# A change to a kernel

A Trainium2 kernel in raw Bass. Each change is traced through the code before it is run; then its result is given, and at the end why.

## The inputs

From the reference program:

~~~python
D_MODEL = 1024
BATCH = 1
SEQ = 512
DEPTH = 2
GRID_W = 64
CTX_LEN = 256
N_MIXERS = 2
N_CONV_LAYERS = (DEPTH + 1) // 2
N_ATTN_LAYERS = DEPTH // 2
CONV_WIDTH = 31
HEAD_DIM = 64
N_HEADS = D_MODEL // HEAD_DIM
N_KV_HEADS = N_HEADS // 4
GQA_GROUP = N_HEADS // N_KV_HEADS
QKV_DIM = (N_HEADS + 2 * N_KV_HEADS) * HEAD_DIM
WINDOW = 128
BLOCK = 128
ROPE_BASE = 10000.0
D_FF = 2816
FFN_CONV_WIDTH = 3
EPS = 1e-6
NEG = -1e30
DEPTH_2 = 1
MIX_WIDTH = D_MODEL
ATTN_HEADS = 6
ATTN_KV_HEADS = 2
ATTN_GROUP = ATTN_HEADS // ATTN_KV_HEADS
ATTN_WIDTH = ATTN_HEADS * HEAD_DIM
ATTN_KV_WIDTH = ATTN_KV_HEADS * HEAD_DIM
BLOCK_Q = 128
N_BUCKETS = 32
MAX_EXACT = N_BUCKETS // 2
MAX_DISTANCE = WINDOW
RWKV_HEADS = 6
RWKV_HEAD_DIM = 64
RWKV_WIDTH = RWKV_HEADS * RWKV_HEAD_DIM
D_DECAY_LORA = 32
D_AAA_LORA = 32
D_MV_LORA = 16
D_GATE_LORA = 64
RWKV_SHIFT_COLS = 3 * RWKV_WIDTH + D_DECAY_LORA + D_AAA_LORA + D_GATE_LORA
MEM_TOKENS = 256
MEM_HEADS = 4
CONV_WIDTH_2 = 3
def setup_inputs(seed=0):
    out = dict(first_inputs(seed))
    for name, value in second_inputs(seed + 1).items():
        if name != "x":
            out[name + "_2"] = value
    return out
def setup_inputs(seed=0):
    import zlib
    import numpy as np
    out = dict(_drawn_inputs(seed))
    spreads = {}
    factors = {'norm1_g': 3.09,
     'conv_b_pw1': 8.0,
     'conv_b_dw': 4.605,
     'conv_ln_g': 2.749,
     'conv_ln_b': 7.936,
     'conv_b_pw2': 4.519,
     'attn_sink': 64.0,
     'ffn_b_dw': 4.151,
     'attn_q_norm_2': 5.678,
     'attn_k_norm_2': 5.225,
     'attn_sinks_2': 41.488,
     'rwkv_w2_2': 8.394,
     'rwkv_k_k_2': 26.946,
     'rwkv_ln_b_2': 33.91,
     'mem_norm_g_2': 6.989,
     'mem_q_norm_2': 8.0,
     'mem_k_norm_2': 8.0,
     'conv_b_2': 11.91,
     'rel_bias_2': 4.381,
     'rwkv_a2_2': 3.026,
     'rwkv_k_a_2': 4.545,
     'rwkv_ln_w_2': 6.387,
     'ffn_norm_g_2': 2.743}
    for name, (base, spread) in spreads.items():
        noise = np.random.default_rng([zlib.crc32(name.encode()), seed]).standard_normal(out[name].shape)
        drawn = base * np.exp(spread * noise) if base else spread * noise
        out[name] = jnp.asarray(drawn.astype(out[name].dtype))
    for name, factor in factors.items():
        out[name] = (out[name] * factor).astype(out[name].dtype)
    return out
~~~

## The kernel

This version passes the check below. Parts that the changes do not touch are left out, as marked.

~~~python
from contextlib import ExitStack
import concourse.bass as bass
from concourse import mybir
import numpy as np
P = 128
D = 1024
KD = D // P
SEQ = 512
CTX = 256
TOK = SEQ + CTX
DFF = 2816
FT = DFF // P
# ... lines 13 to 32 left out
def done(n):
    return n + LEAD
# ... lines 35 to 58 left out
Q0, ROWS_OF, _q = {}, {}, 0
ROWS_AT = []
for _name, _chunks, _rows in STREAMS:
    Q0[_name], ROWS_OF[_name] = _q, _rows
# ... lines 63 to 71 left out
def constants():
# ... lines 73 to 93 left out
    before = np.where(k >= q, 0.0, NEG).astype(np.float32)
    after = np.where(k <= q, 0.0, NEG).astype(np.float32)
    first = np.concatenate([rot, low, high, cos, sin, before, after], 1)
# ... lines 97 to 143 left out
        self.raw = at("raw", r_raw, [2, HALF * P])
        self.w_hi = at("w_hi", r_whi, [2, HALF * P], F32R)
        r_wlo = region(2 * w)
        self.w_lo = at("w_lo", r_wlo, [2, HALF * P], F32R)
# ... lines 148 to 290 left out
    def sem(self, name, counting=True):
        return self.ctx.enter_context(self.nc.semaphore(name))
# ... lines 293 to 312 left out
def build_in(nc, ctx, A, out, stop):
    M = Program(nc, ctx, A)
    sem = M.sem
# ... lines 316 to 320 left out
    s_ada = [sem(f"s_ada{i}", False) for i in range(ADA_FIRST)]
    s_mod = [sem(f"s_mod{i}", False) for i in range(4)]
    s_modt = sem("s_modt", False)
    s_ring = [sem(f"s_ring{i}", False) for i in range(4)]
    s_kf = sem("s_kf", False)
    s_mem = sem("s_mem", False)
# ... lines 327 to 332 stand in the diff
    start_t = sem("start_t")
    start_c = sem("start_c")
    zero_ready = sem("zero_ready")
    sc_ready = sem("sc_ready")
    mod_rows = sem("mod_rows")
    mod_t = sem("mod_t")
    mod_ready = sem("mod_ready")
    sq_ready = sem("sq_ready")
    sq_used = sem("sq_used")
    stat_ready = sem("stat_ready")
    rms_ready = sem("rms_ready")
    rstd_ready = sem("rstd_ready")
    t_ready = sem("t_ready")
    y_ready = sem("y_ready")
    x_ready = sem("x_ready")
    h_ready = sem("h_ready")
    half_tile = sem("half_tile")
    half_h = sem("half_h")
    half_stat = sem("half_stat")
    half_sd = sem("half_sd")
    half_rt = sem("half_rt")
    half_back = sem("half_back")
    half_t = sem("half_t")
    half_y = sem("half_y")
    half_x = sem("half_x")
# ... lines 358 to 361 left out
    v_ready = sem("v_ready")
    tap_done = sem("tap_done")
# ... lines 364 to 366 left out
    cv_cent = sem("cv_cent")
# ... lines 368 to 370 left out
    ln_rt = sem("ln_rt")
# ... lines 372 to 402 left out
    order = ["start", "ada", "n10", "pw1", "ln", "pw2", "n20", "ffn0", "n11", "qkv", "attn", "wo",
             "n21", "ffn1", "final", "mix", "w_in", "mixers", "w_out", "ffn2_norm", "ffn2"]
    if stop:
        order = order[:order.index(stop) + 1]
    streams_of = {"pw1": ["pw1"], "pw2": ["pw2"], "qkv": ["qkv"], "wo": ["wo"],
# ... lines 408 to 414 left out
    w_src = {"pw1": rows(A["conv_w_pw1"][0], 8), "pw2": rows(A["conv_w_pw2"][0], 8),
             "qkv": rows(A["attn_w_qkv"][0], 8), "wo": rows(A["attn_w_o"][0], 8),
# ... lines 417 to 432 left out
    def load_stream(sp, name):
        K, q0 = ROWS_OF[name], Q0[name]
        n, full = N_CHUNKS[name], N_CHUNKS[name] // 4
        def one(it, u):
            slot = (q0 + u) % 2
            c = column(name, it, u)
            if not isinstance(c, int):
                c = sp.snap(c)
            sp.wait_ge(lo_ready, done(q0 + 4 * it + u - 1))
            sp.dma_start(M.raw[:, slot, 0:K * P].rearrange("p (k c) -> p k c", c=P),
                         w_src[name][:, :, bass.ds(c, P)]).then_inc(s_raw[slot], 16)
        if full >= 2 and name not in ("qkv", "w_in"):
# ... lines 445 to 449 left out
        for i in range(4 * full, n):
            if name == "qkv" and i == 2:
                sp.wait_ge(tile_done, done(Q0["qkv"]))
# ... lines 453 to 456 left out
    def low_stream(pool, name, first=0, last=None):
        K, q0 = ROWS_OF[name], Q0[name]
        n, full = N_CHUNKS[name], N_CHUNKS[name] // 4
        def one(it, u):
            slot = (q0 + u) % 2
            pool.wait_ge(hi_ready, done(q0 + 4 * it + u + 1))
            pool.tensor_tensor(M.w_lo[:, slot, 0:K * P], M.raw[:, slot, 0:K * P],
                               M.w_hi[:, slot, 0:K * P].bitcast(F32), ALU.subtract).then_inc(lo_ready, 1)
        if last is not None:
            for i in range(first, last):
                one(i // 4, i % 4)
            return
        if full >= 2:
            with pool.Fori(0, full) as it:
                for u in range(4):
                    one(it, u)
        else:
            full = 0
# ... lines 475 to 484 stand in the diff
            pool.tensor_tensor(M.w_lo[:, slot, 0:K * P], M.raw[:, slot, 0:K * P],
                               M.w_hi[:, slot, 0:K * P].bitcast(F32), ALU.subtract).then_inc(lo_ready, 1)
    def high(act, name, it, u):
        q0 = Q0[name]
        if isinstance(it, int):
            q = q0 + 4 * it + u + 2
            if q >= q_end:
                return
            K = ROWS_AT[q]
        else:
            K = ROWS_OF[name]
        slot = (q0 + u) % 2
        act.wait_ge(s_raw[slot], raw_count(q0, it, u + 2))
        act.wait_ge(tile_done, done(q0 + 4 * it + u + 1))
        act.activation(M.w_hi[:, slot, 0:K * P], M.raw[:, slot, 0:K * P], ACT.Copy).then_inc(hi_ready, 1)
    def high_first(act):
        for q in range(min(2, q_end)):
            act.wait_ge(s_raw[q], 16)
            act.activation(M.w_hi[:, q, 0:ROWS_AT[q] * P], M.raw[:, q, 0:ROWS_AT[q] * P], ACT.Copy)\
                .then_inc(hi_ready, 1)
# ... lines 505 to 510 left out
    def tile_products(pe, name, u, t0, tn, k, at=None, ends=None):
        K, q0 = ROWS_OF[name], Q0[name]
        slot, pair = (q0 + u) % 2, PW1_PAIR[u] if name == "pw1" else (q0 + u) % 4
        hi, lo = moved(name)
        wh = M.w_hi[:, slot, k * P:(k + 1) * P]
        wl = M.w_lo[:, slot, k * P:(k + 1) * P]
        at = t0 if at is None else at
        o = M.pair(pair, at, at + tn)
        first, last = ends or (k == 0, k == K - 1)
        pe.matmul(o, wh, hi[:, k, t0:t0 + tn], start=first, stop=False)
        pe.matmul(o, wh, lo[:, k, t0:t0 + tn], start=False, stop=False)
        return pe.matmul(o, wl, hi[:, k, t0:t0 + tn], start=False, stop=last)
    def chunk_start(pe, name, it, u):
        q0 = Q0[name]
        pe.wait_ge(lo_ready, done(q0 + 4 * it + u + 1))
        if name == "pw1" and u % 2 == 0:
            pe.wait_ge(gate_ready, done(2 * it + u // 2))
        else:
            pe.wait_ge(evac, done(q0 + 4 * it + u - 3))
    def products(pe, name, it, u, segs, from_g=0):
        chunk_start(pe, name, it, u)
        for n, (t0, tn) in enumerate(segs):
            for k in range(ROWS_OF[name]):
                if from_g and n == 0 and u == 0 and isinstance(it, int) and it == 0:
                    pe.wait_ge(g_ready, done(from_g - HALF + k + 1))
                mm = tile_products(pe, name, u, t0, tn, k)
        mm.then_inc(tile_done, 1)
    LAG = 3
    def first_two(pe, name, segs, norm, between=None):
        for step in range(KD + LAG):
            for u, k in ((0, step), (1, step - LAG)):
                if not 0 <= k < KD:
                    continue
                if k == 0:
                    chunk_start(pe, name, 0, u)
                if u == 0 and isinstance(norm, Deferred):
                    pe.wait_ge(norm.x, done(k + 1))
                elif u == 0:
                    pe.wait_ge(x_ready, done(8 * NN[norm] + k + 1))
                for t0, tn in segs:
                    mm = tile_products(pe, name, u, t0, tn, k)
                if k == KD - 1:
# ... lines 553 to 579 stand in the diff
        for m, part in ((6, 0), (7, 0), (6, 1), (7, 1)):
            t0, t1 = PARTS[norm][part]
            if part == 0:
                chunk_start(pe, name, 1, m - 4)
            for k in range(ROWS_OF[name]):
                if (m, part) == (7, 1) and k == at[0]:
# ... lines 586 to 588 left out
                mm = tile_products(pe, name, m - 4, t0, t1 - t0, k, part_cols(norm, part)[0])
            mm.then_inc(tile_done if part else half_tile, 1)
# ... lines 591 to 602 left out
    def first_two_down(pe, name, segs, from_g):
        for u, ks in ((0, range(0, HALF - 1)), (1, range(0, 5)), (0, (HALF - 1,)), (1, range(5, HALF))):
            if ks[0] == 0:
                chunk_start(pe, name, 0, u)
            for k in ks:
                if u == 0:
                    pe.wait_ge(g_ready, done(from_g - HALF + k + 1))
                for t0, tn in segs:
                    mm = tile_products(pe, name, u, t0, tn, k)
            if ks[-1] == HALF - 1:
                mm.then_inc(tile_done, 1)
    def stream_pe(pe, name, segs_of, from_g=0, norm=None, between=None):
        woven = norm or name in ("down00", "down01")
        if norm in SPLIT:
            first_two_halves(pe, name, norm, 2)
        elif norm:
            first_two(pe, name, segs_of(0, 0), norm, between)
        elif woven:
            first_two_down(pe, name, segs_of(0, 0), from_g)
        for it, u in peeled_chunks(pe, N_CHUNKS[name]) if woven else chunks(pe, N_CHUNKS[name]):
            if woven and isinstance(it, int) and it == 0 and u < 2:
                continue
            if name in EARLY and isinstance(it, int) and 4 * it + u >= 6:
                continue
# ... lines 627 to 629 left out
    def start_sp(sp):
        sp.dma_start(M.kb[:, :], A["k_base"]).then_inc(s_kb, 16)
        sp.wait_ge(zero_ready, done(1))
        for name, r in PARAM_ROWS:
            src = A[name]
            if name.endswith("norm_2") and r == 1:
# ... lines 636 to 639 left out
                continue
# ... lines 641 to 668 left out
    def pw1_sp(sp):
        def w(i):
# ... lines 671 to 673 left out
            if i >= 2:
                sp.wait_ge(lo_ready, done(q0 + i - 1))
            c = column("pw1", i // 4, i % 4)
            sp.dma_start(M.raw[:, (q0 + i) % 2, 0:KD * P].rearrange("p (k c) -> p k c", c=P),
# ... lines 678 to 688 left out
        sp.wait_ge(x_ready, done(8))
# ... lines 690 to 787 left out
    def mods_back_act(act):
        for i in range(4):
            act.wait_ge(s_mod[i], 64 * written(MOD_GROUPS + i))
        act.wait_ge(v_ready, done(7))
# ... lines 792 to 794 left out
    def taps_pe(pe, j):
        pe.wait_ge(v_ready, done(j + 1))
# ... lines 797 to 803 left out
    def pw1_pe(pe):
# ... lines 805 to 810 left out
        first, second, third = pairs_of(0)
# ... lines 812 to 836 left out
    def ada_dve(dve):
# ... lines 838 to 841 left out
        dve.drain().then_inc(mod_ready, 1)
    def ada_rest_dve(dve):
# ... lines 844 to 853 left out
        dve.drain().then_inc(mod_ready, 1)
# ... lines 855 to 867 left out
    def norm_source(eng, name, k):
        if name == "ln":
            eng.wait_ge(cv_cent, done(k + 1))
# ... lines 871 to 878 left out
    def norm_pe(pe, name):
        i, pair, w = NN[name], norm_pair(name), NORM_W[name]
        pe.wait_ge(evac, done(NORM_Q[name]))
        pe.wait_ge(sq_used, done(7 * i + 7))
        for t0, tn in (BOTH if w == TOK else LAT):
# ... lines 884 to 886 left out
    SPLIT = ["n20", "n11", "n21"]
# ... lines 888 to 894 left out
        t0, t1 = PARTS[norm][part]
# ... lines 896 to 899 left out
        part = PIECES[n][1]
        return (0, NORM_W[name]) if part is None else PARTS[name][part]
    def wait_h(eng, name, k, part):
        if part == 0 and k >= 6:
            eng.wait_ge(half_h, done(2 * SPLIT.index(name) + k - 5))
        else:
            eng.wait_ge(h_ready, done(H[NORM_H[name]] - 8 + k + 1))
    def square_act(act, name, n):
        before = sums_before(name)
        t0, t1 = piece_cols(name, n)
# ... lines 910 to 915 left out
        if n == 0:
            act.wait_ge(x_ready, done(8 * NN[name]))
# ... lines 918 to 921 left out
        if n >= 3:
            act.wait_ge(sq_used, done(before + n - 2))
        dst = M.n_sq[:, n % 2, t0:t1] if n else M.n_t[:, 0, t0:t1]
        act.activation(dst, src, ACT.Square).then_inc(sq_ready, 1)
    def add_square_dve(dve, name, n):
        if n == 0:
            return
        t0, t1 = piece_cols(name, n)
        dve.wait_ge(sq_ready, done(squares_before(name) + n + 1))
        if n > 1:
            dve.wait_ge(sq_used, done(sums_before(name) + n - 1))
        dve.tensor_tensor(M.n_t[:, 0, t0:t1], M.n_sq[:, n % 2, t0:t1], M.n_t[:, 0, t0:t1], ALU.add).then_inc(sq_used, 1)
    def half_sums(pe, norm, part):
        t0, t1 = PARTS[norm][part]
        nb, q = (t1 - t0) // P, NORM_Q[norm]
        pe.wait_ge(sq_used, done(sums_before(norm) + (7, 9)[part]))
        pe.wait_ge(evac, done(q - 3 + part))
# ... lines 939 to 944 left out
        t0, t1 = PARTS[norm][part]
        return M.gate[0:(t1 - t0) // P, which, SEQ + part * P:SEQ + (part + 1) * P]
    def half_root_act(act, norm, part):
        t0, t1 = PARTS[norm][part]
        nb, q = (t1 - t0) // P, NORM_Q[norm]
        act.wait_ge(half_stat, done(2 * SPLIT.index(norm) + part + 1))
        act.activation(half_row(norm, part, 1), M.pair((q + part) % 4, SEQ, SEQ + P)[0:nb, :], ACT.Sqrt, scale=1.0 / D,
                       bias=M.one[0:nb, 0:1]).then_inc(half_sd, 1)
    def half_root_dve(dve, norm, part):
        dve.wait_ge(half_sd, done(2 * SPLIT.index(norm) + part + 1))
        dve.reciprocal(half_row(norm, part, 0), half_row(norm, part, 1)).then_inc(half_rt, 1)
    def half_roots(pe, norm, part):
        t0, t1 = PARTS[norm][part]
        nb = (t1 - t0) // P
        at = part_cols(norm, part)[0]
        pe.wait_ge(half_rt, done(2 * SPLIT.index(norm) + part + 1))
        if part == 0:
            pe.wait_ge(half_h, done(2 * SPLIT.index(norm) + 1))
        else:
            pe.wait_ge(evac, done(NORM_Q[norm] - 1))
# ... lines 965 to 969 left out
        t0, t1 = PARTS[norm][0]
# ... lines 971 to 973 left out
    def half_times_dve(dve, norm, k):
        t0, t1 = PARTS[norm][0]
        ni = SPLIT.index(norm)
        a, b = part_cols(norm, 0)
        if k == 0:
            dve.wait_ge(half_back, done(2 * ni + 1))
        wait_h(dve, norm, k, 0)
        if k >= 2:
            dve.wait_ge(half_x, done(8 * ni + k - 1))
        dve.scalar_tensor_tensor(out=half_ps(norm, k), in0=M.h[:, k, t0:t1], scalar=half_scale(norm, 0, k)[0],
                                 in1=M.pair(norm_pair(norm), a, b), op0=ALU.mult, op1=ALU.mult).then_inc(half_t, 1)
    def half_low_dve(dve, norm, k):
        t0, t1 = PARTS[norm][0]
        ni = SPLIT.index(norm)
        dve.wait_ge(half_y, done(8 * ni + k + 1))
        dve.scalar_tensor_tensor(out=M.x_lo[:, k, t0:t1], in0=half_ps(norm, k), scalar=half_scale(norm, 0, k)[1],
                                 in1=M.x_hi[:, k, t0:t1].bitcast(F32), op0=ALU.add, op1=ALU.subtract).then_inc(half_x, 1)
    def half_high_act(act, norm, k):
        t0, t1 = PARTS[norm][0]
        act.wait_ge(half_t, done(8 * SPLIT.index(norm) + k + 1))
# ... lines 994 to 996 left out
        t0, t1 = PARTS[norm][1]
        return M.n_t[:, 1, t0:t1]
    def rest_tile(norm, k):
        t0, t1 = PARTS[norm][1]
        return M.n_y[:, k % 2, 0:t1 - t0]
    def rest_root_act(act, norm):
        act.wait_ge(half_back, done(2 * SPLIT.index(norm) + 2))
        a, b = part_cols(norm, 1)
        act.activation(rest_root(norm), M.pair(norm_pair(norm), a, b), ACT.Copy).then_inc(rest_r, 1)
    def rest_high_act(act, norm, k):
        t0, t1 = PARTS[norm][1]
        act.wait_ge(rest_t, done(8 * SPLIT.index(norm) + k + 1))
        if k >= 2:
            act.wait_ge(x_ready, done(8 * NN[norm] + k - 1))
        scale, shift = half_scale(norm, 1, k)
        act.activation(M.n_y[:, k % 2, t0:t1], rest_tile(norm, k), ACT.Identity, scale=scale, bias=shift)
        act.drain()
        act.activation(M.x_hi[:, k, t0:t1], M.n_y[:, k % 2, t0:t1], ACT.Copy).then_inc(rest_y, 1)
    def rest_pool(pool, norm):
        t0, t1 = PARTS[norm][1]
        ni = SPLIT.index(norm)
        def low(k):
            pool.wait_ge(rest_y, done(8 * ni + k + 1))
            pool.tensor_tensor(M.x_lo[:, k, t0:t1], M.n_y[:, k % 2, t0:t1], M.x_hi[:, k, t0:t1].bitcast(F32),
                               ALU.subtract).then_inc(x_ready, 1)
        pool.wait_ge(rest_r, done(ni + 1))
        for k in range(KD):
            wait_h(pool, norm, k, 1)
# ... lines 1025 to 1030 stand in the diff
        own(6)
        square_act(act, norm, 5)
        own(7)
        square_act(act, norm, 6)
        square_act(act, norm, 7)
        own(8)
# ... lines 1037 to 1042 left out
        half_high_act(act, norm, 1)
        half_root_act(act, norm, 1)
        high(act, stream, 1, 3)
        half_high_act(act, norm, 2)
        rest_root_act(act, norm)
        half_high_act(act, norm, 3)
# ... lines 1049 to 1055 stand in the diff
        own(6)
        add_square_dve(dve, norm, 5)
        own(7)
        add_square_dve(dve, norm, 6)
        add_square_dve(dve, norm, 7)
        own(8)
        half_root_dve(dve, norm, 0)
        add_square_dve(dve, norm, 8)
        for k in range(KD):
            half_times_dve(dve, norm, k)
            if k == 0:
                own(9)
                add_square_dve(dve, norm, 9)
                continue
# ... lines 1070 to 1108 left out
    def parts_act(act, X, k):
        t0, t1 = X.cols
        if X is MEMO:
            act.wait_ge(mem_ready, done(k + 1))
        else:
            act.wait_ge(h_ready, done(H["down11" if X is MIX else "w_out"] - 8 + k + 1))
        if k == 0 and X is FFN2:
            V_S.after(act, "lo3")
        elif k == 0:
            act.wait_ge(tile_done, done(Q0["down11"]))
# ... lines 1119 to 1126 left out
    def parts_dve(dve, X, k):
        t0, t1 = X.cols
        dve.wait_ge(X.high, done(k + 1))
        dve.scalar_tensor_tensor(out=X.lo[:, k, :], in0=M.h[:, k, t0:t1], scalar=X.gain(k),
                                 in1=X.hi[:, k, :].bitcast(F32), op0=ALU.mult, op1=ALU.subtract).then_inc(X.x, 1)
# ... lines 1132 to 1145 left out
    def memo_stats_pe(pe):
        pe.wait_ge(MEMO.sum, done(7))
        pe.wait_ge(evac, done(Q0["mem_kv"] - 1))
        pe.matmul(memo_ps(), ones, M.n_t[:, 0, SEQ:TOK], start=True, stop=True).then_inc(mix_stat, 1)
    def mix_stats_pe(pe):
        pe.wait_ge(MIX.sum, done(7))
        pe.wait_ge(mix_sd, done(1))
        pe.wait_ge(evac, done(Q0["w_in"]))
# ... lines 1154 to 1184 left out
    def norm_act(act, name):
# ... lines 1186 to 1197 left out
        if name == "n10":
# ... lines 1199 to 1201 left out
            act.wait_ge(mod_ready, done(1))
        for k in range(KD):
            act.wait_ge(t_ready, done(8 * i + k + 1))
            if k >= 2:
                act.wait_ge(x_ready, done(8 * i + k - 1))
            elif name != "ln":
                act.wait_ge(rstd_ready, done(i + (i < 2)))
# ... lines 1209 to 1215 left out
    def norm_dve(dve, name):
# ... lines 1217 to 1219 left out
        else:
# ... lines 1221 to 1224 left out
            dve.reciprocal(M.pair(pair, 0, w), M.n_y[:, 0, 0:w]).then_inc(rstd_ready, 1)
            dve.wait_ge(rstd_ready, done(i + (i < 2)))
        if name == "n10":
            ada_dve(dve)
        def low(k):
            dve.wait_ge(y_ready, done(8 * i + k + 1))
            dve.tensor_tensor(M.x_lo[:, k, 0:w], M.n_y[:, k % 2, 0:w], M.x_hi[:, k, 0:w].bitcast(F32),
                              ALU.subtract).then_inc(x_ready, 1)
        for k in range(KD):
            src = norm_source(dve, name, k)
            dve.tensor_tensor(M.n_t[:, k % 2, 0:w], M.pair(pair, 0, w), src, ALU.mult).then_inc(t_ready, 1)
# ... lines 1236 to 1238 left out
    def prime(eng, sems):
        for s_ in sems:
            eng.drain().then_inc(s_, LEAD)
# ... lines 1242 to 1257 left out
    def finish_pe(pe):
        pe.wait_ge(h_ready, done(H[h_count[order[-1]]]))
        pe.wait_ge(evac, done(q_end))
        pe.wait_ge(x_ready, done(8 * sum(st in NN for st in order)))
# ... lines 1262 to 1274 left out
    M.rows_out_t = rows_out
# ... lines 1276 to 1280 left out
    DVE_TAPS = TAPS - PE_TAPS - POOL_TAPS
    NEXT_AT = 12
    def pw1_dve(dve):
        q0 = Q0["pw1"]
        cw = COL["conv_w_dw"]
        def gated(j):
            dve.wait_ge(tile_done, done(q0 + 2 * j + 2))
# ... lines 1288 to 1292 left out
            ins.then_inc(v_ready, 1)
        dve.wait_ge(zero_ready, done(3))
        gated(0)
        for j in range(8):
            dve.wait_ge(v_ready, done(j + 1))
            dve.wait_ge(pe_taps, done(j + 1))
            for i in range(DVE_TAPS):
# ... lines 1300 to 1302 left out
                for n, (t0, t1, at) in enumerate(((0, SEQ, VLAT), (SEQ, TOK, VCTX))):
# ... lines 1304 to 1306 left out
                    step = (2 * DVE_TAPS + 1) * j + 2 * i + n
                    if i:
                        dve.wait_ge(tap_done, done(step - 1))
                    dve.scalar_tensor_tensor(out=o, in0=src, scalar=w, in1=o, op0=ALU.mult, op1=ALU.add)\
                        .then_inc(tap_done, 1)
            dve.wait_ge(tap_done, done((2 * DVE_TAPS + 1) * (j + 1) - 1))
            dve.wait_ge(pool_tap, done(SUMS * (j + 1)))
            dve.tensor_tensor(M.pair(j % 2), M.pc[:, j % 2, :], M.pair(j % 2), ALU.add).then_inc(tap_done, 1)
    SUMS = POOL_TAPS - 1
    def tap_act(act, j, n):
        m = SUMS * j + n - 1
        if n == 0:
            act.wait_ge(v_ready, done(j + 1))
            if j >= 2:
                act.wait_ge(tap_done, done((2 * DVE_TAPS + 1) * (j - 1)))
# ... lines 1322 to 1326 left out
        for t0, t1, at in ((0, SEQ, VLAT), (SEQ, TOK, VCTX)):
# ... lines 1328 to 1337 left out
    def pw1_act(act):
        groups = 0
        def sigmoid(j):
            act.wait_ge(tile_done, done(Q0["pw1"] + 2 * j + 1))
            if j >= 2:
                act.wait_ge(v_ready, done(j - 1))
# ... lines 1344 to 1376 left out
    def copy_conv(act, j):
        pair = j % 2
        act.wait_ge(tap_done, done((2 * DVE_TAPS + 1) * (j + 1)))
        act.activation(M.cv[:, j, :], M.pair(pair), ACT.Identity, bias=M.col("conv_b_dw", j)).then_inc(cv_ready, 1)
        act.wait_ge(cv_ready, done(j + 1))
        act.drain().then_inc(evac, 2)
    def mean_pe(pe):
        pair = Q0["pw2"] % 4
        pe.wait_ge(evac, done(Q0["pw2"] - 4))
# ... lines 1386 to 1395 left out
    def ln_pe(pe):
        i = NN["ln"]
        pe.wait_ge(evac, done(NORM_Q["ln"]))
        for k in range(KD):
# ... lines 1400 to 1403 left out
            mm.then_inc(sq_used if k < KD - 1 else stat_ready, 1)
        pe.wait_ge(ln_rt, done(1))
# ... lines 1406 to 1409 left out
    def ln_square_act(act, k):
        i = NN["ln"]
        if k == 0:
            act.wait_ge(x_ready, done(8 * i))
        act.wait_ge(cv_cent, done(k + 1))
        if k >= 2:
            act.wait_ge(sq_used, done(7 * i + k - 1))
# ... lines 1417 to 1420 left out
    def ln_root_dve(dve):
        dve.wait_ge(ln_sd, done(1))
        dve.reciprocal(ln_row(0), ln_row(1)).then_inc(ln_rt, 1)
# ... lines 1424 to 1449 left out
    def mean_dve(dve):
        pair = Q0["pw2"] % 4
        dve.wait_ge(mu_ready, done(1))
        for k in range(KD):
            dve.scalar_tensor_tensor(out=M.cv[:, k, :], in0=M.pair(pair), scalar=-1.0 / D, in1=M.cv[:, k, :],
                                     op0=ALU.mult, op1=ALU.add).then_inc(cv_cent, 1)
    def pw2_act(act):
        q0 = Q0["pw2"]
# ... lines 1458 to 1463 left out
        def piece(n):
            m, part = PIECES[n]
            if part:
                act.wait_ge(tile_done, done(q0 + m + 1))
# ... lines 1468 to 1470 left out
        for m in range(6):
            high(act, "pw2", m // 4, m % 4)
            act.wait_ge(tile_done, done(q0 + m + 1))
# ... lines 1474 to 1477 left out
    def pw2_dve(dve):
        q0 = Q0["pw2"]
        def piece(n):
# ... lines 1481 to 1484 left out
            if part:
                ins.then_inc(evac, 1)
            dve.drain().then_inc(h_ready if part else half_h, 1)
        for m in range(6):
            dve.wait_ge(f_res, done(m + 1))
            dve.tensor_tensor(M.h[:, m, :], M.pair((q0 + m) % 4), M.h[:, m, :], ALU.add).then_inc(evac, 1)
            dve.drain().then_inc(h_ready, 1)
# ... lines 1492 to 1501 left out
    def up_act(act, b, hf, w):
        name = f"up{b}{hf}"
        q0, g0 = Q0[name], HALF * (2 * b + hf)
        zero_tap = SHIFTS[b].index(0)
        for i in range(2 * HALF):
            it, u = i // 4, i % 4
            if u % 2 == 0:
                high(act, name, it, u)
                continue
            j, slot = 2 * it + u // 2, u // 2
# ... lines 1512 to 1515 left out
            else:
                act.wait_ge(tile_done, done(q0 + 4 * it + u + 1))
            for t, pr, dst in ((0, pa, M.f_a), (1, pb, M.f_b)):
                ins = act.activation(dst[:, slot, 0:w], M.pair(pr, 0, w), ACT.Identity,
# ... lines 1520 to 1522 left out
            act.wait_ge(taps_ready, done(g + 1))
            act.activation(M.pair(pa, 0, w), M.f_a[:, slot, 0:w], ACT.Silu).then_inc(silu_ready, 1)
            act.wait_ge(prod_ready, done(g + 1))
            g_hi = M.g2_hi if b == 2 else M.g_hi
            act.activation(g_hi[:, bass.ds(j, 1), 0:w], M.pair(pb, 0, w), ACT.Copy).then_inc(ghi_ready, 1)
    def up_dve(dve, b, hf, w):
# ... lines 1529 to 1534 stand in the diff
                o = M.pair((q0 + u) % 4, 0, w)
                dve.wait_ge(tile_done, done(q0 + 4 * it + u + 1))
                ins = dve.tensor_tensor(o, o, M.rt[:, :], ALU.mult)
                if u % 2:
                    ins.then_inc(scaled, 1)
            if u % 2 == 0:
                continue
            j, slot = 2 * it + u // 2, u // 2
# ... lines 1543 to 1545 left out
            for n, tap in enumerate(t for t in range(3) if SHIFTS[b][t]):
# ... lines 1547 to 1549 left out
                for t, pr, dst in ((0, pa, M.f_a), (1, pb, M.f_b)):
                    for t0, t1 in segs:
                        o0, o1 = (t0 - sh, t1) if sh < 0 else (t0, t1 - sh)
                        ins = dve.scalar_tensor_tensor(
                            out=dst[:, slot, o0:o1], in0=M.pair(pr, o0 + sh, o1 + sh),
                            scalar=ffn_cols(b, tap, t, hf, j), in1=dst[:, slot, o0:o1],
# ... lines 1556 to 1558 left out
            dve.tensor_tensor(M.pair(pb, 0, w), M.pair(pa, 0, w), M.f_b[:, slot, 0:w], ALU.mult)\
                .then_inc(prod_ready, 1)
            dve.wait_ge(ghi_ready, done(g + 1))
            dve.tensor_tensor(g_lo[:, bass.ds(j, 1), 0:w], M.pair(pb, 0, w),
                              g_hi[:, bass.ds(j, 1), 0:w].bitcast(F32), ALU.subtract).then_inc(g_ready, 1)
            dve.drain().then_inc(evac, 2)
    def plain_high(act, name):
        for it, u in chunks(act, N_CHUNKS[name]):
# ... lines 1567 to 1571 left out
            if isinstance(it, int):
                early_act(act, name, 4 * it + u)
        early_act(act, name, 8)
    def piece_dve(dve, name, n, gain):
        m, part = PIECES[n]
        norm, q0 = EARLY[name], Q0[name]
        t0, t1 = PARTS[norm][part]
        a, b = part_cols(norm, part)
        if part:
            dve.wait_ge(tile_done, done(q0 + m + 1))
        else:
            dve.wait_ge(half_tile, done(2 * SPLIT.index(norm) + m - 5))
        o = M.h[:, m, t0:t1]
        dve.scalar_tensor_tensor(out=o, in0=M.pair((q0 + m) % 4, a, b), scalar=gain, in1=o, op0=ALU.mult, op1=ALU.add)
        if part:
            dve.drain().then_inc(evac, 1)
        dve.drain().then_inc(h_ready if part else half_h, 1)
    def down_dve(dve, b, hf, w):
        name = f"down{b}{hf}"
        q0 = Q0[name]
# ... lines 1592 to 1594 left out
        for m in range(8):
# ... lines 1596 to 1598 left out
            dve.wait_ge(tile_done, done(q0 + m + 1))
# ... lines 1600 to 1607 left out
            dve.drain().then_inc(evac, 1)
            dve.drain().then_inc(h_ready, 1)
# ... lines 1610 to 1646 left out
    def att_pe(pe, X):
# ... lines 1648 to 1655 left out
        def turn(u):
            x = X.units[u]
            pe.wait_ge(att_n, done(X.u0 + u + 1))
            for m, (k0, nk, _) in enumerate(x.parts):
                j = X.piece[u] + m
                if j >= 3:
                    eng, count = X.pieces[j - 3]
                    if eng == "A":
                        pe.wait_ge(att_ea, done(X.ea0 + count))
                    else:
                        pe.wait_ge(att_ed, done(X.ed0 + count))
# ... lines 1667 to 1670 left out
        def values(g, half):
# ... lines 1672 to 1678 left out
            for o, v, rhs, first, last in todo[half * len(todo) // 2:(half + 1) * len(todo) // 2]:
                mm = pe.matmul(o, v, rhs, start=first, stop=last, skip_group_check=True)
# ... lines 1681 to 1692 left out
    def bring_out(eng, copy, X, u, which, turned, brought):
        x, g = X.units[u], X.group_of[u]
        for m, (k0, nk, by) in enumerate(x.parts):
            if by != which:
                continue
# ... lines 1698 to 1704 left out
    def att_dve(dve, X):
# ... lines 1706 to 1726 left out
        def low(g):
            grp = X.groups[g]
            dve.wait_ge(att_h, done(X.g0 + g + 1))
            dve.tensor_tensor(grp.lo, grp.acc, grp.hi.bitcast(F32), ALU.subtract).then_inc(att_x, 1)
# ... lines 1731 to 1767 left out
    def qkv_segs(it, u):
        return LAT if not isinstance(it, int) or 4 * it + u < 8 else BOTH
    def qkv_act(act):
        q0 = Q0["qkv"]
# ... lines 1772 to 1774 left out
            act.activation(M.q2[HD:P, n, 1, :], rope_ps(n)[HD:P, :], ACT.Copy).then_inc(q_hi, 1)
        for n in range(12):
            high(act, "qkv", n // 4, n % 4)
            act.wait_ge(tile_done, done(q0 + n + 1))
            pr = (q0 + n) % 4
            if n < 8:
# ... lines 1781 to 1786 stand in the diff
            if n == 4:
                act.wait_ge(s_kf, 16)
                act.activation(M.fr[:, 0:2 * P], M.kb[:, 0:2 * P], ACT.Copy)
                act.activation(M.fr[:, 2 * P:4 * P], M.kf[:, kf_mask:kf_mask + 2 * P], ACT.Copy).then_inc(fr_ready, 1)
            if 2 <= n < 10:
# ... lines 1792 to 1794 left out
    def rope_ps(n):
        return M.pair((Q0["qkv"] + n) % 4, SEQ, 2 * SEQ)
    def qkv_pe(pe):
        q0 = Q0["qkv"]
# ... lines 1799 to 1803 left out
        def rotate(n):
            pe.wait_ge(evac, done(q0 + n + 1))
# ... lines 1806 to 1808 left out
        first_two_halves(pe, "qkv", "n11", 1)
        pe.wait_ge(s_kf, 16)
        for n in range(12):
            if n >= 8:
                rope_free(n - 4)
            if n == 8:
                pe.wait_ge(x_ready, done(8 * (NN["n11"] + 1)))
            if n >= 2:
                products(pe, "qkv", n // 4, n % 4, qkv_segs(n // 4, n % 4))
            if n == 2:
                pe.wait_ge(half_sd, done(2 * SPLIT.index("n11") + 2))
            if n == 3:
                pe.wait_ge(rest_r, done(SPLIT.index("n11") + 1))
# ... lines 1822 to 1827 stand in the diff
            dve.tensor_tensor(M.q2[HD:P, n, 0, :], rope_ps(n)[0:HD, :], M.q2[0:HD, n, 0, :].bitcast(F32), ALU.subtract)
            dve.tensor_tensor(M.q2[0:HD, n, 1, :], rope_ps(n)[HD:P, :], M.q2[HD:P, n, 1, :].bitcast(F32),
                              ALU.subtract).then_inc(q_lo, 1)
        for n, x in enumerate(rope_tiles()):
            dve.wait_ge(evac, done(Q0["qkv"] + n + 1))
            dve.tensor_tensor(M.gate[:, n % 2, 0:SEQ], x, kf_cos, ALU.mult)
# ... lines 1834 to 1845 left out
    def prep_pe(pe):
        pe.wait_ge(evac, done(Q0["wo"]))
# ... lines 1848 to 1874 left out
    def prep_dve(dve):
        for g in range(4):
            dve.wait_ge(turn_c, done(g + 1 + g // 2))
            dve.tensor_tensor(M.k_lo[:, g, :], M.pair(DUP_PAIR[g]), M.k_hi[:, g, :].bitcast(F32), ALU.subtract)\
                .then_inc(k_lo, 1)
    def groups1():
        eye_r = M.fr[:, 0:P]
        before, after = M.fr[:, 2 * P:3 * P], M.fr[:, 3 * P:4 * P]
        out_ = []
        for g in range(4):
            for i in range(4):
# ... lines 1886 to 1904 left out
                def products(pt, g=g, tiles=list(range(lo, hi + 1)) + [4, 5]):
# ... lines 1906 to 1926 left out
    def wo_dve(dve):
        q0 = Q0["wo"]
# ... lines 1929 to 1931 left out
        for m in range(6):
            dve.wait_ge(tile_done, done(q0 + m + 1))
            o = M.h[:, m, 0:SEQ]
            dve.scalar_tensor_tensor(out=o, in0=M.pair((q0 + m) % 4, 0, SEQ), scalar=M.mods[:, 48 + 16 + m, 0:1],
                                     in1=o, op0=ALU.mult, op1=ALU.add).then_inc(evac, 1)
            dve.drain().then_inc(h_ready, 1)
            early_dve(dve, "wo", m)
        tail_dve(dve, "wo", piece)
    class Steps:
        def __init__(self, name, names):
            self.sem, self.names, self.next = sem(name), names, 0
        def after(self, eng, name):
            eng.wait_ge(self.sem, done(self.names.index(name) + 1))
# ... lines 1945 to 2000 left out
    def tables_act(act):
        act.wait_ge(tile_done, done(Q0["mem_kv"]))
# ... lines 2003 to 2012 left out
    def mem_load_act(act):
        act.wait_ge(x_ready, done(8 * (NN["n21"] + 1)))
# ... lines 2015 to 2033 left out
    def head_square(act, j):
        i = HEADS[j]
        x, w, _, _ = head_tile(i)
        act.wait_ge(evac, done(Q0["w_in"] + i + 1 if i < 6 else Q0["mem_kv"] + i - 5))
# ... lines 2038 to 2084 left out
        q0 = Q0["w_in"]
# ... lines 2086 to 2184 left out
    def w_in_dve(dve):
        q0 = Q0["w_in"]
# ... lines 2187 to 2189 left out
        for u in range(4):
            dve.wait_ge(tile_done, done(Q0["mem_kv"] + u + 1))
            dve.tensor_tensor(M.mkv[:, u, :], M.pair((Q0["mem_kv"] + u) % 4, SEQ, TOK), M.rm[:, :], ALU.mult)\
                .then_inc(evac, 1)
        mix_stats_dve(dve)
        def add_previous(p):
            c = W_IN_ORDER[p]
            S_S.after(dve, f"os{p}")
            dve.scalar_tensor_tensor(out=M.pj[:, c, 1:SEQ], in0=M.pair((q0 + p) % 4, 0, SEQ - 1),
                                     scalar=M.col("rwkv_mu_2", c - 5), in1=M.pj[:, c, 1:SEQ], op0=ALU.mult, op1=ALU.add)\
                .then_inc(evac, 1)
        for p in range(17):
            dve.wait_ge(tile_done, done(q0 + p + 1))
            o = M.pair((q0 + p) % 4, 0, SEQ)
            if p < SHIFTED_AT:
                dve.tensor_tensor(M.pj[:, W_IN_ORDER[p], :], o, M.rt0[:, :], ALU.mult).then_inc(evac, 1)
# ... lines 2206 to 2242 left out
    def groups2():
        out_ = []
        for i in range(4):
# ... lines 2246 to 2259 left out
            def products(pt, tiles=list(range(lo, i + 1))):
                pt4 = pt.rearrange("p (t r k) -> p t r k", r=6, k=P)
                for g in (0, 1):
                    for n, t in enumerate(tiles):
                        for a in (0, 1):
                            first = 3 * g + (g + a) % 2
                            count = 2 if first + 2 < 3 * g + 3 else 1
# ... lines 2267 to 2349 left out
    def rw_pre_act(act):
        act.wait_ge(evac, done(Q0["w_out"]))
# ... lines 2352 to 2472 left out
    def rw_pre_pool(pool):
        pool.wait_ge(evac, done(Q0["w_out"]))
# ... lines 2475 to 2643 left out
    def w_out_part(pe, u_, ks):
# ... lines 2645 to 2648 left out
        if ks == LATE:
            mm.then_inc(tile_done, 1)
# ... lines 2651 to 2706 left out
        for step in (deviation, turned, high_part):
# ... lines 2708 to 2795 left out
        for step in (variance, normed, gated, low_part):
            step(3)
    def w_out_dve(dve):
        q0 = Q0["w_out"]
# ... lines 2800 to 2803 left out
        for m in range(8):
# ... lines 2805 to 2807 left out
            dve.wait_ge(tile_done, done(q0 + m + 1))
            o = M.h[:, m, 0:SEQ]
            dve.tensor_tensor(o, M.pair((q0 + m) % 4, 0, SEQ), o, ALU.add).then_inc(evac, 1)
            dve.drain().then_inc(h_ready, 1)
            early_dve(dve, "w_out", m)
        early_dve(dve, "w_out", 8)
    M.n_param_dma = count_param_dmas()
# ... lines 2815 to 2827 left out
    def _(pool):
        prime(pool, [rest_t, P_S.sem, lo_ready, zero_ready, diag_ready, pool_tap, tap_prod])
# ... lines 2830 to 2845 left out
        for name in used_streams:
# ... lines 2847 to 2851 left out
            if name == "w_out":
# ... lines 2853 to 2859 left out
                continue
            if name == "pw1":
                pw1_pool(pool)
            elif name != "pw2":
                low_stream(pool, name)
    @block.scalar
    def _(act):
        prime(act, [mod_rows, hi_ready, start_c, sc_ready, sq_ready, rms_ready, ln_sd, half_sd, half_y, rest_r, rest_y, y_ready, gate_ready, cv_ready,
# ... lines 2868 to 2873 left out
        for st in order:
# ... lines 2875 to 2890 left out
            if st == "pw1":
                pw1_act(act)
                act.wait_ge(mod_ready, done(2))
            if st == "pw2":
                pw2_act(act)
            if st == "qkv":
# ... lines 2897 to 2908 left out
    def _(pe):
        prime(pe, [ln_back, half_tile, half_stat, half_back, pe_taps, mod_t, tile_done, ada_used, start_t, stat_ready, mu_ready, mem_t, out_t, mix_stat, ffn2_stat, rope_r, turn_t, att_s, att_t, att_o, T_S.sem])
        start_pe(pe)
        for st in order:
# ... lines 2913 to 2917 left out
            elif st in NN and st != "ln" and st not in SPLIT:
# ... lines 2919 to 2921 left out
            if st == "mixers":
                pe.wait_ge(evac, done(Q0["w_out"]))
# ... lines 2924 to 2934 left out
            if st == "qkv":
# ... lines 2936 to 2945 left out
                    stream_pe(pe, f"up{b}{hf}", lambda it, u: segs, norm=None if hf else ["n20", "n21", FFN2][b],
                              between=(lambda: ffn2_stats_pe(pe)) if b == 2 else None)
                    if (b, hf) == (1, 1):
                        down11_pe(pe)
                    else:
                        stream_pe(pe, f"down{b}{hf}", lambda it, u: segs, from_g=HALF * (2 * b + hf + 1))
# ... lines 2952 to 2958 stand in the diff
        dve.drain().then_inc(h_ready, 8)
        for st in order:
            if st == "ln":
                mean_dve(dve)
            if st in NN and st not in SPLIT:
                norm_dve(dve, st)
# ... lines 2965 to 2977 left out
            if st == "qkv":
# ... lines 2979 to 2999 left out
def kernel(**inputs):
# ... lines 3001 to 3007 left out
    for name, a in list(given.items()) + list(constants().items()):
# ... lines 3009 to 3014 left out
~~~

## The check

Each version is built for the chip and then run in the instruction-level simulator with its race detector on. The run must end, and the outputs must be finite and agree with the reference within bounds. A version can fail by a data race, a semaphore race, a deadlock, NaN or inf, wrong values, a read of memory that it has not written, or a refusal by the build. The simulator fills memory that was never written with NaN and refuses most reads of bytes that still belong to an earlier tile.

## Change 1, to the kernel above

~~~diff
--- before.py
+++ after.py
@@ -327,6 +327,7 @@
     s_out = sem("s_out", False)
     hi_ready = sem("hi_ready")
     lo_ready = sem("lo_ready")
+    third_lo = sem("third_lo")
     tile_done = sem("tile_done")
     evac = sem("evac")
     ada_used = sem("ada_used")
@@ -475,10 +476,21 @@
         for i in range(4 * full, n):
             one(i // 4, i % 4)
     AFTER = {"up00": "n20", "qkv": "n11", "up10": "n21"}
+    def third_low(dve, name):
+        K, q0 = ROWS_OF[name], Q0[name]
+        slot = q0 % 2
+        dve.wait_ge(hi_ready, done(q0 + 3))
+        dve.tensor_tensor(M.w_lo[:, slot, 0:K * P], M.raw[:, slot, 0:K * P],
+                          M.w_hi[:, slot, 0:K * P].bitcast(F32), ALU.subtract).then_inc(third_lo, 1)
+    def third_taken(pool, name):
+        pool.wait_ge(third_lo, done(list(AFTER).index(name) + 1))
+        pool.drain().then_inc(lo_ready, 1)
     def low_rest(pool, name):
         K, q0 = ROWS_OF[name], Q0[name]
         for it, u in peeled_chunks(pool, N_CHUNKS[name]):
-            if isinstance(it, int) and it == 0 and u < 2:
+            if isinstance(it, int) and it == 0 and u < 3:
+                if u == 2 and name != "qkv":
+                    third_taken(pool, name)
                 continue
             slot = (q0 + u) % 2
             pool.wait_ge(hi_ready, done(q0 + 4 * it + u + 1))
@@ -553,27 +565,29 @@
                     mm.then_inc(tile_done, 1)
                     if u == 0 and between:
                         between()
-    HALF_LAG = 3
+    def half_steps(part):
+        if part == 0:
+            lag = 3
+            return [(u, k) for step in range(KD + lag) for u, k in ((0, step), (1, step - lag)) if 0 <= k < KD]
+        first = [(0, k) for k in range(5)] + [(1, 0), (1, 1), (0, 5), (1, 2), (1, 3), (0, 6), (1, 4), (0, 7)]
+        return first + [(1, k) for k in range(5, KD)]
     def first_two_halves(pe, name, norm, count):
         i, ni = NN[norm], SPLIT.index(norm)
         for part, (t0, t1) in enumerate(PARTS[norm][:count]):
-            for step in range(KD + HALF_LAG):
-                if part == 0 and step == 0:
+            for u, k in half_steps(part):
+                if (part, u, k) == (0, 0, 0):
                     half_sums(pe, norm, 1)
-                if part == 0 and step == 2:
+                if (part, u, k) == (0, 0, 2):
                     half_roots(pe, norm, 1)
-                for u, k in ((0, step), (1, step - HALF_LAG)):
-                    if not 0 <= k < KD:
-                        continue
-                    if k == 0 and part == 0:
-                        chunk_start(pe, name, 0, u)
-                    if u == 0 and part == 0:
-                        pe.wait_ge(half_x, done(8 * ni + k + 1))
-                    elif u == 0:
-                        pe.wait_ge(x_ready, done(8 * i + k + 1))
-                    mm = tile_products(pe, name, u, t0, t1 - t0, k)
-                    if k == KD - 1 and part == count - 1:
-                        mm.then_inc(tile_done, 1)
+                if k == 0 and part == 0:
+                    chunk_start(pe, name, 0, u)
+                if u == 0 and part == 0:
+                    pe.wait_ge(half_x, done(8 * ni + k + 1))
+                elif u == 0:
+                    pe.wait_ge(x_ready, done(8 * i + k + 1))
+                mm = tile_products(pe, name, u, t0, t1 - t0, k)
+                if k == KD - 1 and part == count - 1:
+                    mm.then_inc(tile_done, 1)
     def last_two_halves(pe, name):
         norm = EARLY[name]
         at = {"pw2": (2, 7), "down01": (0, 5), "wo": (0, 5)}[name]
@@ -1025,6 +1039,8 @@
             pool.tensor_tensor(rest_tile(norm, k), M.h[:, k, t0:t1], rest_root(norm), ALU.mult).then_inc(rest_t, 1)
             if k:
                 low(k - 1)
+            if k == 6 and norm == "n11":
+                third_taken(pool, "qkv")
         low(KD - 1)
     def tail_act(act, stream, own):
         norm = EARLY[stream]
@@ -1049,7 +1065,7 @@
         for k in range(4, KD):
             half_high_act(act, norm, k)
             rest_high_act(act, norm, k - 4)
-        for k in range(4, KD):
+        for k in range(4, KD if norm != "n11" else 5):
             rest_high_act(act, norm, k)
     def tail_dve(dve, stream, own):
         norm = EARLY[stream]
@@ -1529,6 +1545,8 @@
         name = f"up{b}{hf}"
         q0, g0 = Q0[name], HALF * (2 * b + hf)
         segs = [(0, SEQ)] + ([(SEQ, TOK)] if w == TOK else [])
+        if name in AFTER:
+            third_low(dve, name)
         g_hi, g_lo = (M.g2_hi, M.g2_lo) if b == 2 else (M.g_hi, M.g_lo)
         for it, u in chunks(dve, 2 * HALF):
             if b == 2:
@@ -1781,6 +1799,9 @@
                 if n >= 4:
                     act.wait_ge(q_sum, done(n - 3))
                 act.activation(M.qs[:, n % 4, :], M.pair(pr, 0, SEQ), ACT.Copy).then_inc(evac, 1)
+                if n == 0:
+                    for k in range(5, KD):
+                        rest_high_act(act, "n11", k)
             else:
                 dst = (M.k_ if n < 10 else M.v_)[:, n % 2, :]
                 act.activation(dst, M.pair(pr), ACT.Copy).then_inc(evac, 1)
@@ -1822,6 +1843,7 @@
             if 1 <= n <= 10:
                 rotate(n - 1)
     def qkv_dve(dve):
+        third_low(dve, "qkv")
         dve.wait_ge(s_kf, 16)
         def low(n):
             dve.wait_ge(q_hi, done(n + 1))
@@ -2952,7 +2974,7 @@
         finish_pe(pe)
     @block.vector
     def _(dve):
-        prime(dve, [ln_rt, half_h, half_rt, half_t, half_x, sq_used, evac, mod_ready, rstd_ready, t_ready, x_ready, h_ready, v_ready, tap_done, cv_cent,
+        prime(dve, [ln_rt, third_lo, half_h, half_rt, half_t, half_x, sq_used, evac, mod_ready, rstd_ready, t_ready, x_ready, h_ready, v_ready, tap_done, cv_cent,
                     taps_ready, prod_ready, g_ready, out_c, MIX.x, MIX.sum, MEMO.x, MEMO.sum, FFN2.x, FFN2.sum,
                     mix_t, scaled, rope_c, q_sum, q_lo, k_lo, att_m, att_n, att_ed, att_x, V_S.sem])
         dve.wait_ge(start_c, done(3 + KD))
~~~

### Trace

1. Hunks in order.
 - New semaphore `third_lo`.
 - New `third_low` (DVE writes `w_lo` slot `q0 % 2` from `raw` and `w_hi`) and `third_taken` (Pool waits for it, then a drain raises `lo_ready`). `low_rest` skips u = 2.
 - `half_steps` replaces the lag loop in `first_two_halves`; part 1 gets a new order over two PSUM pairs.
 - `rest_pool` calls `third_taken(pool, "qkv")` at k = 6 for n11.
 - The tail on Act issues `rest_high_act` only up to k = 4 for n11.
 - `up_dve` starts with `third_low` for names in `AFTER`.
 - `qkv_act` issues `rest_high_act` for k = 5, 6, 7 after the n = 0 copy.
 - `qkv_dve` starts with `third_low`.
 - `prime` on DVE adds `third_lo`.

2. Counts of `third_lo`. It is primed by DVE with LEAD, and `done(n)` is n + LEAD. `AFTER` lists up00, qkv, up10, so the Pool waits are done(1), done(2), done(3). The DVE stage order is ffn0 (up00), qkv, ffn1 (up10), one increment each; `if name in AFTER` excludes up01, up11, up20 and up21. Only DVE increments it. The counts match.

3. Does `lo_ready` keep one increment per chunk, in order? For up00, `low_rest` skips u = 0 and 1, and at u = 2 calls `third_taken`, so the value becomes done(q0+3); u = 3 gives done(q0+4). For qkv the u = 2 increment comes from `rest_pool` at k = 6, and `low_rest` skips it because of `name != "qkv"`. One each, all on Pool. The call sites of `low_rest` and the first-two `low_stream` are left out; what is printed fits chunks 0 and 1 being lowered before `rest_pool`.

4. Data order around `third_low`. Its wait `hi_ready, done(q0 + 3)` is the high part of chunk q0+2. `high` with u = 0 first waits `s_raw[slot]` (raw landed) and `tile_done, done(q0 + 1)` (chunk 0's products, the last readers of `w_lo` slot 0, are finished). So the DVE write follows the PE reads. PE reads the new `w_lo` after `lo_ready` done(q0+3), which Pool raises only after `third_lo`. The next overwrite of raw slot 0 (u = 4) waits `lo_ready, done(q0 + 3)`, and the next `w_hi` write there waits `tile_done` done(q0+3). All three buffers are covered.

5. Legality: a DVE `tensor_tensor` with two SBUF inputs on all partitions, subtract, writing a float32r tile. `low` in `norm_dve` does the same kind of operation into `x_lo`. Both inputs start in the same quadrant, so the different-quadrant hang condition in the Trainium skill's VectorE page is not met. `pool.drain().then_inc` puts the increment on a drain. No SBUF is added.

6. `half_steps`, part 0: lag 3 gives (0,0),(0,1),(0,2),(0,3),(1,0),(0,4),(1,1) and so on to (1,7), as before. `half_sums` falls before (0,0) and `half_roots` before (0,2); at the old step 2 the only pair was (0,2), so the position is the same.

7. Part 1: (0,0) to (0,4), (1,0), (1,1), (0,5), (1,2), (1,3), (0,6), (1,4), (0,7), then (1,5), (1,6), (1,7). Each u has k = 0 to 7 once and ascending, so `start` at 0 and `stop` at 7 hold. Does some (1,k) run before x k is ready? Only u = 0 waits, but (1,4) follows (0,4), and (1,5) follows (0,7). `tile_done` goes to (0,7) before (1,7). The two chunks use different pairs, `(q0 + u) % 4`, so one `start` does not clear the other's bits. With count = 1 (qkv) only part 0 runs and increments there.

8. Can DVE block for up00 or up10? DVE waits for `hi_ready` done(q0+3); Act raises it in `up_act` at i = 0 after `tile_done` done(q0+1). That needs part 1, hence `x_ready` for all eight k, from Pool's `rest_pool`, fed by Act's `rest_high_act`, all issued in the tail for n20 and n21. Part 0 needs `half_x`, raised in DVE's tail, before `up_dve`. Pool reaches `third_taken` only after `rest_pool`. No edge returns to the blocked DVE instruction. SP's load of chunk 2 needs `lo_ready` done(q0+1) only.

9. The qkv chain, with ni = 1. The Act tail issues k = 0 to 4. Pool at k = 5: `rest_t` count 6, then `low(4)` waits the fifth `rest_y`, which is present. Pool at k = 6: `rest_t` count 7, then `low(5)` waits the sixth `rest_y`, now issued in `qkv_act`.
 - Act at n = 0: `high(act, "qkv", 0, 0)` waits `tile_done` done(q0+1). PE raises it after part 0 alone, which needs `half_x` and not the remaining `x_ready`. Then the `qs` copy, then k = 5, whose `rest_t` 6 and `x_ready` 8i+4 exist.
 - Pool: `low(5)` passes. `third_taken` waits `third_lo` done(2); DVE needs `hi_ready` done(q0+3), already raised at n = 0. Then `rest_t` count 8.
 - Act k = 6 needs `rest_t` 7 and `x_ready` 8i+5 (from `low(4)`): present. Act k = 7 needs `rest_t` 8 and `x_ready` 8i+6 (from `low(5)`): present.
 - Act n = 1 waits chunk 1, finished by part 0. PE chunk 2 waits `lo_ready` done(q0+3): raised.
 No cycle appears.

10. Could SP close a cycle? For qkv at i = 2 it waits `tile_done, done(Q0["qkv"])`, which is the end of down01. Some lines after it are left out; the printed wait does not depend on the moved work. PE's `s_kf` wait comes after part 0, so chunk 0 is already counted.

11. Does anything use x part 1 too early? `qkv_segs` gives LAT for chunks 0 to 7; at n = 8 PE waits `x_ready, done(8 * (NN["n11"] + 1))`. The PSUM source of the rest root is copied by `rest_root_act`, which stays in the tail, and PE's n = 3 wait on `rest_r` still covers it.

12. Buffers of the delayed work, the `M.h` source and the scale and shift columns apart: `n_y` rows 0 and 1 (columns 0 to t1-t0 and t0 to t1), `n_t` row 1, and `x_hi`/`x_lo` part 1. Evac of chunk 0 now precedes k = 5 to 7, so DVE's rope for n = 0 and the `qs[:, 0]` copy may run before them. The printed rope write goes to `M.gate[:, n % 2, 0:SEQ]`, away from these names. Where `qs` lies in SBUF and what the remaining rope lines write are left out; an alias there would be a race. In the old order, the `qs[:, 0]` copy already had no order against Pool's last `low(7)` read of `n_y`, since chunk 0 does not need part 1. That speaks against `qs[:, 0]` overlapping that part of `n_y`, but does not settle the hidden rope lines.

13. Within `rest_pool`: Pool's write of `n_y[:, k % 2, 0:...]` at k = 7 follows `low(5)`, whose `rest_y` wait covers Act's read of k = 5. Act's write at k = 7 waits `x_ready` 8i+6, the `low(5)` read of the same row. The inserted `third_taken` alters neither.

14. Weighing. Counts, loop orders and the three-way chain between Act, Pool and DVE all close. The riskiest new access is DVE's write of `w_lo` slot `q0 % 2`, closed by `act.wait_ge(tile_done, done(q0 + 4 * it + u + 1))` ahead of `hi_ready`, and by `pool.wait_ge(third_lo, ...)` ahead of `lo_ready`. The remaining risk is a race through a hidden alias with the delayed n11 work. The forecast is a pass.

Verdict before the run: it passes the check (chance of passing: 79 in 100).

### Result

The version passed the check.

## Why change 1 passed

A near version deadlocked:

~~~text
DeadlockException: Deadlock detected!
simulate(): machine quiescent with 5 timeline(s) still parked — deadlock:
  Core 0: PL waits for DVE, DVE waits for ACT, ACT waits for SP, SP waits for PL.
  The program has branches, so an instruction said to be still to come may never run.
  Core 0: PL is stuck at I-1386 (Drain, just before kernel.py:497): third_lo (Sem127) is 1 and must be >= 9. DVE I-17925 (TensorTensor, kernel.py:483) would add 1, but comes 191 instructions after I-20632, where DVE is stuck; 1 more instruction would add to it.
[cut]
~~~

From that version to this one:

~~~diff
--- before.py
+++ after.py
@@ -2975,5 +2975,5 @@
     @block.vector
     def _(dve):
-        prime(dve, [ln_rt, half_h, half_rt, half_t, half_x, sq_used, evac, mod_ready, rstd_ready, t_ready, x_ready, h_ready, v_ready, tap_done, cv_cent,
+        prime(dve, [ln_rt, third_lo, half_h, half_rt, half_t, half_x, sq_used, evac, mod_ready, rstd_ready, t_ready, x_ready, h_ready, v_ready, tap_done, cv_cent,
                     taps_ready, prod_ready, g_ready, out_c, MIX.x, MIX.sum, MEMO.x, MEMO.sum, FFN2.x, FFN2.sum,
                     mix_t, scaled, rope_c, q_sum, q_lo, k_lo, att_m, att_n, att_ed, att_x, V_S.sem])
~~~

The most fragile point is the new count. Every `third_taken` waits on `done(list(AFTER).index(name) + 1)`, and `done(n)` is `n + LEAD`, so `third_lo` must start at LEAD. The line that ensures this is DVE's `prime(dve, [ln_rt, third_lo, ...`, which raises each listed semaphore by LEAD through a drain.

The near version differs only by leaving `third_lo` out of that list. Its message says the semaphore "is 1 and must be >= 9". Nine is `done(1)`, so LEAD is 8. The 1 is up00's `third_low`, which had run. The two increments still to come fit qkv and up10, likely in that order; all three together make 3, so 9 could never be reached. Pool then never raised `lo_ready` for up00's third chunk. SP waited for Pool, Act for SP and DVE for Act, with the next `third_low` behind the stuck DVE instruction.

With the prime, the values after the three increments are 9, 10 and 11, matching the waits `done(1)` to `done(3)`. The data is safe too: `hi_ready` at `done(q0 + 3)` follows `tile_done` at `done(q0 + 1)`, so chunk 0's products have finished with the `w_lo` slot. The counting rule comes from the code; LEAD's value follows from the message.

The trace in hindsight. The forecast was right. Step 2 decided it: the prime by LEAD, one DVE increment for each name in `AFTER`, and waits for `done(1)`, `done(2)` and `done(3)`. Steps 3 and 4 close the handover to `lo_ready` and the reuse of `w_lo`. Step 14 ranks the `w_lo` write as riskiest, whereas the near run shows the missing prime to be the nearer fault; step 2 had already covered it. Steps 3, 10 and 12 partly rest on left-out lines. The pass settles their doubts for the simulator: neither a wrong `lo_ready` count nor a hidden alias made it fail. A run on a chip is not run.

To carry over. When a change adds a semaphore whose waits go through an offset such as `done(n) = n + LEAD`, check that it is primed by that offset, then count the increments against the waits in stage order.
